# A change to a kernel

A Trainium2 kernel in raw Bass. Each change is traced through the code before it is run; then its result is given, and at the end why.

## The inputs

From the reference program:

~~~python
D_MODEL = 2048
BATCH = 1
SEQ = 512
DEPTH = 1
D_PLE = 256
RMS_EPS = 1e-6
POOL_WINDOWS = (2, 4, 8, 16)
N_POOL_GROUPS = 4
POOL_GROUP_DIM = 128
D_POOL = N_POOL_GROUPS * POOL_GROUP_DIM
N_HEADS = 12
QK_NOPE_DIM = 128
QK_ROPE_DIM = 64
QK_HEAD_DIM = QK_NOPE_DIM + QK_ROPE_DIM
V_HEAD_DIM = 128
Q_LORA_RANK = 512
KV_LORA_RANK = 512
D_ATTN = N_HEADS * V_HEAD_DIM
ROPE_THETA = 10000.0
Q_BLOCK = 128
D_MIX = D_POOL + D_ATTN
D_IN = D_POOL + Q_LORA_RANK + KV_LORA_RANK + QK_ROPE_DIM
PEER_HEADS = 8
PEER_N_KEYS = 128
PEER_N_EXPERTS = PEER_N_KEYS * PEER_N_KEYS
PEER_TOPK = 16
PEER_HALF_DIM = 128
PEER_QUERY_DIM = 2 * PEER_HALF_DIM
PEER_TOKEN_CHUNK = 128
PEER_V_SCALE = 0.5
kernel_name = "hymba_pool_mla_peer_block"
_drawn_inputs = setup_inputs
def setup_inputs(seed: int = 0) -> dict:
    key = jax.random.key(seed)
    ks = jax.random.split(key, 24)
    f32 = jnp.float32
    nrm = lambda k, shape, sc: jax.random.normal(k, shape, f32) * sc
    gain = lambda k, shape: 1.0 + 0.02 * jax.random.normal(k, shape, f32)
    L = DEPTH
    return {
        "x": jax.random.normal(ks[0], (BATCH, SEQ, D_MODEL), f32),
        "p": jax.random.normal(ks[1], (DEPTH, BATCH, SEQ, D_PLE), f32),
        "positions": jnp.broadcast_to(jnp.arange(SEQ, dtype=jnp.int32), (BATCH, SEQ)),
        "mix_norm_g": gain(ks[2], (L, D_MODEL)),
        "w_in": nrm(ks[3], (L, D_MODEL, D_IN), D_MODEL ** -0.5),
        "pool_w": nrm(ks[4], (L, N_POOL_GROUPS, POOL_GROUP_DIM, POOL_GROUP_DIM), POOL_GROUP_DIM ** -0.5),
        "pool_scale": gain(ks[5], (L, D_POOL)),
        "q_norm_g": gain(ks[6], (L, Q_LORA_RANK)),
        "w_uq": nrm(ks[7], (L, Q_LORA_RANK, N_HEADS * QK_HEAD_DIM), Q_LORA_RANK ** -0.5),
        "kv_norm_g": gain(ks[8], (L, KV_LORA_RANK)),
        "w_ukv": nrm(ks[9], (L, KV_LORA_RANK, N_HEADS * (QK_NOPE_DIM + V_HEAD_DIM)), KV_LORA_RANK ** -0.5),
        "w_o": nrm(ks[10], (L, D_MIX, D_MODEL), D_MIX ** -0.5),
        "ffn_norm_g": gain(ks[11], (L, D_MODEL)),
        "peer_wq": nrm(ks[12], (L, D_MODEL, PEER_HEADS * PEER_QUERY_DIM), D_MODEL ** -0.5),
        "peer_sub_keys": nrm(ks[13], (L, PEER_HEADS, 2, PEER_N_KEYS, PEER_HALF_DIM), PEER_HALF_DIM ** -0.5),
        "peer_u": nrm(ks[14], (L, PEER_N_EXPERTS, D_MODEL), D_MODEL ** -0.5),
        "peer_v": nrm(ks[15], (L, PEER_N_EXPERTS, D_MODEL), PEER_V_SCALE),
        "ple_norm_g": gain(ks[16], (L, D_MODEL)),
        "ple_w_gate": nrm(ks[17], (L, D_MODEL, D_MODEL), D_MODEL ** -0.5),
        "ple_w_proj": nrm(ks[18], (L, D_PLE, D_MODEL), D_PLE ** -0.5),
        "final_norm_g": gain(ks[19], (D_MODEL,)),
    }
def setup_inputs(seed=0):
    import zlib
    import numpy as np
    out = dict(_drawn_inputs(seed))
    spreads = {}
    factors = {'pool_scale': 18.488,
     'q_norm_g': 5.738,
     'kv_norm_g': 4.477,
     'ple_norm_g': 64.0,
     'final_norm_g': 8.472,
     'ffn_norm_g': 5.907}
    for name, (base, spread) in spreads.items():
        noise = np.random.default_rng([zlib.crc32(name.encode()), seed]).standard_normal(out[name].shape)
        drawn = base * np.exp(spread * noise) if base else spread * noise
        out[name] = __import__('jax').numpy.asarray(drawn.astype(out[name].dtype))
    for name, factor in factors.items():
        out[name] = (out[name] * factor).astype(out[name].dtype)
    return out
~~~

## The kernel

This version passes the check below. Parts that the changes do not touch are left out, as marked.

~~~python
from contextlib import ExitStack
import concourse.bass as bass
import numpy as np
from concourse import mybir
F32 = mybir.dt.float32
F32R = mybir.dt.float32r
BF16 = mybir.dt.bfloat16
U32 = mybir.dt.uint32
I32 = mybir.dt.int32
ALU = mybir.AluOpType
ACT = mybir.ActivationFunctionType
AX = mybir.AxisListType
P = 128
T = 512
D = 2048
DC = D // P
TC = T // P
EPS = 1e-6
HEADS = 12
LC = 512 // P
# ... lines 21 to 23 left out
PH = 8
TOPK = 16
NK = 128
HK = PH * TOPK
TD = 384
TCD = TD // P
# ... lines 30 to 36 left out
U_HEAD = U_V + N_V - 1
U_WO = U_HEAD + HEADS
U_WQ = U_WO + DC
# ... lines 40 to 48 stand in the diff
U_PROJ = U_PEER + N_PEER
U_GATE = U_PROJ + 2
C_IDENT, C_IOTA, C_MASK, C_DUP = 0, 128, 256, 384
# ... lines 52 to 62 stand in the diff
def build_block(nc, x_t, p_t, positions, gains, consts, rope_cols, pool_inv, w_in, pool_w, w_head, w_v,
                w_o, w_q, keys, u_t, u_rows, v, w_proj, w_gate, out_t):
    ctx = ExitStack()
# ... lines 66 to 72 stand in the diff
        raw = [at(f"raw{s}", 4 * K * s, [P, 8, P]) for s in range(2)]
        w_hi = [at(f"w_hi{s}", (8 + 8 * s) * K, [P, 16, P], F32R) for s in range(2)]
        w_lo = [at(f"w_lo{s}", (24 + 8 * s) * K, [P, 16, P], F32R) for s in range(2)]
        h_at, one, two, rest = 40 * K, 72 * K, 136 * K, 200 * K
# ... lines 77 to 82 left out
        ident = at("ident", rest, [P, P])
        iota = at("iota", rest + 512, [P, P])
        ones = at("ones", rest + K, [P, P])
# ... lines 86 to 92 stand in the diff
        row_inv = at("row_inv", rest + 2 * K + 704, [P, TC])
        rinv = at("rinv", rest + 3 * K, [P, T])
# ... lines 95 to 101 stand in the diff
        ident_r = at("ident_r", rest + 17 * K, [P, P], F32R)
        rinv_col = at("rinv_col", rest + 17 * K + 512, [P, 2])
# ... lines 104 to 129 left out
        carrier = at("carrier", one + 54 * K, [P, 1])
        cand = at("cand", one + 18 * K, [P, TC, TOPK, TOPK])
# ... lines 132 to 138 stand in the diff
        b_pos = at("b_pos", one + 50 * K + 256, [P, TC, TOPK], U32)
        pos_hl = [at(f"pos_hl{i}", one + 51 * K + 256 * i, [P, TC * TOPK], U32) for i in range(2)]
        b_exp = at("b_exp", one + 52 * K, [P, TC, TOPK])
# ... lines 142 to 157 stand in the diff
        h_pre = [at(f"h_pre{i}", one + 27 * K + (3 + i) * H, [P, TD]) for i in range(2)]
        row_acc = at("row_acc", one + 35 * K, [P, D])
# ... lines 160 to 168 left out
        bank = [ctx.enter_context(nc.psum_tensor(f"bank{i}", [P, T], F32)) for i in range(8)]
        def sem(name):
            return ctx.enter_context(nc.semaphore(name))
        raw_loaded = [sem(f"raw_loaded{s}") for s in range(2)]
        hi_ready = sem("hi_ready")
        lo_ready = sem("lo_ready")
# ... lines 175 to 222 left out
        s_done = sem("s_done")
# ... lines 224 to 250 stand in the diff
        dots_gelu, mix_ready = sem("dots_gelu"), sem("mix_ready")
# ... lines 252 to 254 left out
        x3_hi_ready, x3_ready, h3_sq = (sem(f"x3_{n}") for n in ("hi", "ready", "sq"))
        proj_done, act_proj_out, dve_proj_out = sem("proj_done"), sem("act_proj_out"), sem("dve_proj_out")
        gate_pre, gate_sig, gate_mul, h_end = (sem(f"gate_{n}") for n in ("pre", "sig", "mul", "end"))
# ... lines 258 to 264 stand in the diff
            return m if m or not par else GROUP
# ... lines 266 to 273 left out
        def chunk2(tensor, n):
            if isinstance(n, int):
# ... lines 276 to 282 stand in the diff
            return (U_PEER + 1 + k + par) % 2
        def spilled(n):
            return n * GROUP + GROUP - 1
        block = ctx.enter_context(nc.Block())
        @block.sync
        def _(sp):
            def load_unit(u, halves, parts=(0, 1)):
                for s in parts:
                    if not isinstance(u, int) or u > 0:
                        sp.wait_ge(lo_ready, 2 * u - 1 + s)
                    dst, src = halves(s)
                    sp.dma_start(dst, src).then_inc(raw_loaded[s], 16)
            def packed(w, n):
                return lambda s: (raw[s][:, :, :], w[n, :, 8 * s:8 * s + 8, :])
# ... lines 297 to 308 left out
            sp.dma_start(dup[:, :], consts[:, C_DUP:C_DUP + P]).then_inc(const_in, 16)
            sp.dma_start(rope_c[:, :], rope_cols).then_inc(const_in, 16)
            sp.dma_start(p_inv[:, :, :], pool_inv).then_inc(const_in, 16)
            sp.dma_start(pool_wt[:, :, :], pool_w).then_inc(const_in, 16)
            sp.dma_start(pos_i[:, :], positions.to_broadcast([P, T])).then_inc(const_in, 16)
# ... lines 314 to 318 left out
            for n in range(N_V):
                load_unit(U_V + n, packed(w_v, n))
            load_unit(U_HEAD + 1, head_w(1))
# ... lines 322 to 330 stand in the diff
            sp.dma_start(k_all[:, :, :], keys).then_inc(keys_in, 16)
            load_unit(U_WQ + 1, packed(w_q, 1))
            with sp.Fori(1, PH) as i:
# ... lines 334 to 375 stand in the diff
                peer_group(2 * g2, 0)
                peer_group(2 * g2 + 1, 1)
            peer_group(N_GROUPS - 2, 0)
            sp.wait_ge(row_done, 2 * ROWS)
            sp.dma_start(pt[:, :, :], p_t).then_inc(p_in, 16)
# ... lines 381 to 385 left out
            for i in range(DC // 2):
                sp.wait_ge(fin_ready, 2 * i + 2)
                sp.dma_start(out_t[:, 2 * i:2 * i + 2, :], proj[:, 2 * i:2 * i + 2, :]).then_inc(out_stored, 16)
            sp.wait_ge(out_stored, 16 * (DC // 2))
        @block.tensor
        def _(pe):
# ... lines 392 to 397 left out
            def unit(u, slot, out, x_hi, x_lo, before=None, quarter_done=None):
                for b in range(16):
# ... lines 400 to 403 left out
                    mm = passes(out, b, slot, x_hi(b), x_lo(b), b == 0, b == 15)
# ... lines 405 to 418 left out
            def unit_dense(u, slot, k, **more):
                unit(u, slot, tokens(bank[k][:, 0:TD]), dense_x2(x2_hi), dense_x2(x2_lo), **more)
# ... lines 421 to 555 left out
            def key_scores(n, k):
                pe.wait_ge(q_ready, n + 1)
                for t in range(TC):
                    mm = pe.matmul(bank[2 + k][:, t * P:(t + 1) * P], q_f[k][:, t * P:(t + 1) * P],
# ... lines 560 to 568 left out
            def spill(n, k, u, slot, quarter_done=None):
                if not isinstance(n, int) or n >= 2:
                    pe.wait_ge(spill_out, n - 1)
                unit_dense(u, slot, 4 + k, quarter_done=quarter_done)
# ... lines 573 to 584 left out
            pe.wait_ge(s_ready, 2 * PH - 2)
            key_scores(2 * PH - 1, 1)
            def sparse_rows(i):
                if i >= 2:
                    pe.wait_ge(rows_out, i - 1)
                for j in range(4):
                    out = bank[6 + i % 2][:, j * P:(j + 1) * P]
# ... lines 592 to 635 stand in the diff
                for j in range(4):
# ... lines 637 to 649 stand in the diff
                unit_dense(u, slot, b)
            def second_product(g, par, q, u, slot, first=False):
                if q == 0:
                    pe.wait_ge(e_ready, GROUP * g + GROUP)
                half_in(u, 0)
                half_in(u, 1)
                for c in range(4):
                    if not (first and q == 0):
                        pe.wait_ge(v_added, 16 * g + 4 * q - 3 + c)
                    for m in range(GROUP):
                        a = a_slot(m, par)
                        mm = passes(bank[2 + c][:, 0:TD], 4 * m + c, slot, a_hi[a][:, :], a_lo[a][:, :],
# ... lines 662 to 708 left out
        def _(act):
            def hi(u, slot, halves=(0, 1), n=8):
                for s in halves:
                    act.wait_ge(raw_loaded[s], 16 * u + 16)
                    if s == 0 and not (isinstance(u, int) and u < 2):
                        act.wait_ge(weights_used, u - 1)
                    act.activation(w_hi[slot][:, 8 * s:8 * s + n, :], raw[s][:, 0:n, :], ACT.Copy)\
                       .then_inc(hi_ready, 1)
            def alone():
                act.wait_ge(small_in, 16)
# ... lines 719 to 833 left out
            def spill(n, k, u):
                if not isinstance(n, int) or n >= 1:
                    alone()
                    act.wait_ge(spill_stored, 16 * n)
                act.wait_ge(weights_used, u + 1)
                act.activation(h_out[:, :], bank[4 + k][:, 0:TD], ACT.Copy).then_inc(spill_out, 1)
                act.wait_ge(spill_out, n + 1)
                act.dma_start(h_dram[n], h_out[:, :]).then_inc(spill_stored, 16)
# ... lines 842 to 859 left out
            score_out(2 * PH - 1, 1)
# ... lines 861 to 867 stand in the diff
                    rows_evict(2 * e + 1)
# ... lines 869 to 906 stand in the diff
            def gated_hi(j, a):
                act.wait_ge(e_gated, j + 1)
                act.activation(a_hi[a][:, :], h_a[:, :], ACT.Copy).then_inc(e_hi, 1)
# ... lines 910 to 912 left out
            def third_hi(c):
                act.wait_ge(v_added, 16 * (N_GROUPS - 1) + c + 1)
# ... lines 915 to 920 left out
            def peer_group(g, par, first=False, last=False):
# ... lines 922 to 937 left out
                for q in range(4):
                    k = 4 + q - (1 if last else 0)
                    hi(peer_unit(g, k), peer_slot(k, par))
# ... lines 941 to 948 stand in the diff
                peer_group(2 * g2, 0)
                peer_group(2 * g2 + 1, 1)
            act.wait_ge(row_done, ROWS)
# ... lines 952 to 957 left out
            for c in range(2):
                act.activation(pt_hi[:, c, :], pt[:, c, :], ACT.Copy).then_inc(p_hi, 1)
# ... lines 960 to 986 left out
        def _(dve):
            def lo(u, slot, halves=(0, 1), n=8):
                for s in halves:
                    dve.wait_ge(hi_ready, 2 * u + s + 1)
                    dve.tensor_tensor(w_lo[slot][:, 8 * s:8 * s + n, :], raw[s][:, 0:n, :],
                                      w_hi[slot][:, 8 * s:8 * s + n, :].bitcast(F32), ALU.subtract)\
                       .then_inc(lo_ready, 1)
# ... lines 994 to 1152 left out
            def step_by_step(done):
                k = [0]
                def step(ins, max_next=False):
                    k[0] += 1
                    ins.then_inc(topk_step, 1)
                    if max_next:
                        before_max(topk_step, done + k[0])
                    else:
                        dve.wait_ge(topk_step, done + k[0])
# ... lines 1162 to 1165 left out
            LOWEST = -3.0e38
            def top16(step, values, index, src, cut, n):
                for t in range(TC):
                    ins = dve.max(values[:, t, 0:8], src[:, t, 0:n])
                step(ins, max_next=True)
                for t in range(TC):
                    dve.max_index(index[:, t, 0:8], values[:, t, 0:8], src[:, t, 0:n])
                    ins = dve.match_replace(cut[:, t, 0:n], values[:, t, 0:8], src[:, t, 0:n], LOWEST)
                step(ins, max_next=True)
                for t in range(TC):
                    ins = dve.max(values[:, t, 8:16], cut[:, t, 0:n])
                step(ins, max_next=True)
                for t in range(TC):
                    ins = dve.max_index(index[:, t, 8:16], values[:, t, 8:16], cut[:, t, 0:n])
# ... lines 1180 to 1190 left out
            def keys_and_gates(step, hd):
                dve.tensor_tensor(b_exp[:, :, :], b_v[:, :, :], b_v[:, :, 0:1].to_broadcast([P, TC, TOPK]),
                                  ALU.subtract).then_inc(gate_in, 1)
                flat = b_pos[:, :, :].rearrange("p t k -> p (t k)")
                dve.tensor_scalar(pos_hl[0][:, :], flat, 4, None, ALU.logical_shift_right)
                step(dve.tensor_scalar(pos_hl[1][:, :], flat, 15, None, ALU.bitwise_and))
                for p in range(2):
# ... lines 1198 to 1217 stand in the diff
            lo(U_WQ + 2, U_WQ % 2)
            query_out(1, 1, U_WQ + 1)
            with dve.Fori(1, PH) as i:
                u = 4 * i + U_WQ - 2
                step, k = step_by_step(PER_TOPK * (i - 1))
# ... lines 1223 to 1229 left out
                query_out(2 * i + 1, 1, u + 2)
                lo(u + 4, U_WQ % 2)
# ... lines 1232 to 1246 stand in the diff
                dve.wait_ge(row_in[b], 16 * loads)
                dve.scalar_tensor_tensor(row[b][:, :], row[b][:, :], 1.0, x_rows[:, :], ALU.mult, ALU.mult,
                                         accum_out=column(dots, k)).then_inc(row_done, 1)
            def row_mix(k, b, loads):
                dve.wait_ge(row_in[b], 16 * loads)
                dve.wait_ge(row_done, k + ROWS)
# ... lines 1253 to 1288 stand in the diff
                    scores = h_pre[par]
                else:
                    dve.wait_ge(weights_used, u + 1)
                    scores = bank[b]
                dve.tensor_tensor(h_s[:, :], scores[:, 0:TD], rinv[:, 0:TD], ALU.mult).then_inc(e_scaled, 1)
# ... lines 1294 to 1301 stand in the diff
                dve.tensor_tensor(a_lo[a][:, :], h_a[:, :], a_hi[a][:, :].bitcast(F32), ALU.subtract)\
# ... lines 1303 to 1306 left out
            def add_acc(i):
                dve.wait_ge(acc_turned, i + 1)
                hc = h[:, 4 * i:4 * i + 4, TD:T]
                dve.tensor_tensor(hc, tokens(bank[6 + i % 2][:, :]), hc, ALU.add).then_inc(acc_added, 1)
            def peer_group(g, g2, par, first=False, last=False, rows=lambda s: None, turn=False):
# ... lines 1312 to 1341 left out
                for q in range(4):
                    k = 3 + q - (1 if last else 0)
                    lo(peer_unit(g, k + 1), peer_slot(k + 1, par), halves=(0,))
                    for c in range(4):
# ... lines 1346 to 1350 left out
                        dve.tensor_tensor(hc, bank[2 + c][:, 0:TD], hc, ALU.add).then_inc(v_added, 1)
# ... lines 1352 to 1359 left out
            def third_lo(c):
                dve.wait_ge(x3_hi_ready, c + 1)
# ... lines 1362 to 1377 stand in the diff
                peer_group(2 * g2, g2, 0, rows=dots_of(2 * g2))
# ... lines 1379 to 1381 left out
            dve.tensor_tensor(mix[:, :], mix[:, :], gate_rows[:, :], ALU.mult).then_inc(mix_ready, 1)
# ... lines 1383 to 1404 left out
            def gate_out(n, k, more=True):
# ... lines 1406 to 1412 left out
                dve.tensor_tensor(chunk(h, n), chunk(h, n), g_mul[:, :], ALU.add).then_inc(h_end, 1)
# ... lines 1414 to 1420 left out
            for c in range(DC):
                dve.scalar_tensor_tensor(proj[:, c, :], h[:, c, :],
                                         gain[:, G_FIN - C_GAIN + c:G_FIN - C_GAIN + c + 1], rinv[:, :],
# ... lines 1424 to 1429 stand in the diff
                    pool.wait_ge(pool_step, c - 1)
                pool.tensor_tensor(x_acc[:, :], sq_x[:, 0, :] if c == 1 else x_acc[:, :], sq_x[:, c, :], ALU.add)\
                    .then_inc(pool_step, 1)
            steps = [0]
            def win_do(ins):
                steps[0] += 1
                ins.then_inc(win_step, 1)
                pool.wait_ge(win_step, steps[0])
            for g, w in enumerate(WINDOWS):
# ... lines 1439 to 1449 left out
                pool.tensor_tensor(z[:, 9 + g, :], win[i][:, :], z[:, 9 + g, :], ALU.subtract).then_inc(pooled, 1)
# ... lines 1451 to 1456 left out
            with pool.Fori(1, HEADS // 2) as i:
# ... lines 1458 to 1512 stand in the diff
                pool.wait_ge(h3_sq, c + 1)
                pool.wait_ge(acc_step, ACC + c + 1)
                pool.tensor_tensor(acc[:, :], acc[:, :], sq_h[c % 2][:, :], ALU.add).then_inc(acc_step, 1)
# ... lines 1516 to 1526 left out
    return c
# ... lines 1528 to 1534 stand in the diff
def kernel(x, p, positions, mix_norm_g, w_in, pool_w, pool_scale, q_norm_g, w_uq, kv_norm_g, w_ukv, w_o,
# ... lines 1536 to 1575 left out
~~~

## The check

Each version is built for the chip and then run in the instruction-level simulator with its race detector on. The run must end, and the outputs must be finite and agree with the reference within bounds. A version can fail by a data race, a semaphore race, a deadlock, NaN or inf, wrong values, a read of memory that it has not written, or a refusal by the build. The simulator fills memory that was never written with NaN and refuses most reads of bytes that still belong to an earlier tile.

## Change 1, to the kernel above

~~~diff
--- before.py
+++ after.py
@@ -40,9 +40,7 @@
 GROUP = 4
 N_GROUPS = NK // GROUP
 U_ALONE = U_WQ + 2 * PH + 2 * (PH - 1)
-ALONE = 7
-ALONE_POOL = 3
-U_BLOCK = U_ALONE + ALONE
+ALONE = N_GROUPS - 2 * (PH - 1)
 U_PEER = U_WQ + 2 * PH + N_GROUPS
 PER_GROUP = 7
 N_PEER = PER_GROUP * N_GROUPS
@@ -52,11 +50,10 @@
 C_GAIN = 512
 G_MIX, G_FFN, G_PLE, G_FIN, G_Q, G_KV, G_POOL = (C_GAIN + o for o in (0, 16, 32, 48, 64, 68, 72))
 N_GAIN = 76
-TB = 32
-N_TB = TD // TB
-OH = 8
+PUTS = TCD * TOPK
+N_ZERO = 24
 ROWS = HK
-EARLY = ALONE - ALONE_POOL + N_TB
+EARLY = 16
 PER_G = 8
 G_DOT = (ROWS - EARLY) // PER_G
 G_MIX = ROWS // PER_G
@@ -66,7 +63,9 @@
     with ctx:
         base = (nc.sbuf_base + 63) // 64 * 64
         h_dram = nc.dram_tensor("spilled_scores", (N_GROUPS, P, TD), F32, kind="Internal").ap()
-        g_dram = nc.dram_tensor("gate_matrix", (N_TB, P, NK, TB), F32, kind="Internal").ap()
+        g_cells = nc.dram_tensor("gate_matrix", (NK * NK * TD, 1), F32, kind="Internal").ap()
+        g_zero = g_cells.rearrange("(n p c) a -> n p (c a)", n=N_ZERO, p=P)
+        g_groups = g_cells.rearrange("(g i j t) a -> g j i (t a)", g=N_GROUPS, i=GROUP, j=P)
         def at(name, offset, shape, dtype=F32):
             return nc.alloc_sbuf_tensor_at(name, shape, dtype, offset=base + offset)
         K = 1024
@@ -86,7 +85,7 @@
         ident_b = at("ident_b", rest + K + 512, [P, P], BF16)
         mask_b = at("mask_b", rest + K + 768, [P, P], BF16)
         gain = at("gain", rest + 2 * K, [P, N_GAIN])
-        rope_c = at("rope_c", rest + 2 * K + 320, [P, 2])
+        rope_c = at("rope_c", rest + 2 * K + 320, [P, 2 + TCD])
         p_inv = at("p_inv", rest + 2 * K + 352, [P, 4, 16])
         neg_max = at("neg_max", rest + 2 * K + 640, [P, TC])
         row_sum = at("row_sum", rest + 2 * K + 672, [P, TC])
@@ -95,7 +94,8 @@
         table = at("table", rest + 5 * K, [P, T])
         acc = table
         x_rows = at("x_rows", rest + 7 * K, [P, D])
-        expert = at("expert", rest + 15 * K, [P, ROWS], U32)
+        zeros = x_rows
+        expert = at("expert", rest + 15 * K, [P, PH, TOPK], U32)
         gate_rows = at("gate_rows", rest + 15 * K + 512, [P, ROWS])
         dots = at("dots", rest + 16 * K, [P, ROWS])
         mix = at("mix", rest + 16 * K + 512, [P, ROWS])
@@ -132,7 +132,10 @@
         cand_cut = at("cand_cut", one + 22 * K, [P, TC, TOPK * TOPK])
         pick = [at(f"pick{i}", one + (26 + 4 * i) * K, [P, TC * TOPK, TOPK]) for i in range(2)]
         picked = [at(f"picked{i}", one + (34 + 4 * i) * K, [P, TC * TOPK, TOPK]) for i in range(2)]
-        sel = [at(f"sel{i}", one + (42 + 2 * i) * K, [P, TC, PH, TOPK]) for i in range(3)]
+        pair = [at(f"pair{i}", one + 42 * K + 256 * i, [P, TC, TOPK]) for i in range(2)]
+        pair_e = at("pair_e", one + 42 * K + 512, [P, TC, TOPK])
+        gates_all = at("gates_all", one + 59 * K, [P, TC, PH, TOPK])
+        cell = at("cell", one + 61 * K, [P, TCD, PH, TOPK], U32)
         t_v = [at(f"t_v{i}", one + 48 * K + 256 * i, [P, TC, TOPK]) for i in range(2)]
         t_i = [at(f"t_i{i}", one + 49 * K + 256 * i, [P, TC, TOPK], U32) for i in range(2)]
         b_v = at("b_v", one + 50 * K, [P, TC, TOPK])
@@ -142,16 +145,11 @@
         b_sum = at("b_sum", one + 52 * K + 256, [P, TC])
         b_inv = at("b_inv", one + 52 * K + 320, [P, TC])
         t_if = [at(f"t_if{i}", one + 53 * K + 256 * i, [P, TC, TOPK]) for i in range(2)]
-        hk_t = [at(f"hk_t{i}", one + 2 * K * i, [P, TD]) for i in range(3)]
-        one_i = [at(f"one_i{i}", one + (6 + 4 * i) * K, [P, OH, NK]) for i in range(2)]
-        one_g = [at(f"one_g{i}", one + (14 + 4 * i) * K, [P, OH, NK]) for i in range(2)]
-        one_j = [at(f"one_j{i}", one + (22 + 4 * i) * K, [P, OH, NK]) for i in range(2)]
-        g_blk = [at(f"g_blk{i}", one + (30 + 16 * i) * K, [P, NK, TB]) for i in range(2)]
-        h_out = at("h_out", one + 62 * K, [P, TD])
+        h_out = at("h_out", one + 62 * K + 512, [P, TD])
         H = TD * 4
         a_hi = [at(f"a_hi{i}", one + H * i, [P, TD], F32R) for i in range(5)]
         a_lo = [at(f"a_lo{i}", one + H * (5 + i), [P, TD], F32R) for i in range(5)]
-        g_tile = [at(f"g_tile{i}", one + (15 + 6 * i) * K, [P, N_TB, GROUP, TB]) for i in range(2)]
+        g_tile = [at(f"g_tile{i}", one + (15 + 6 * i) * K, [P, GROUP, TD]) for i in range(2)]
         h_s = at("h_s", one + 27 * K, [P, TD])
         h_g = at("h_g", one + 27 * K + H, [P, TD])
         h_a = at("h_a", one + 27 * K + 2 * H, [P, TD])
@@ -224,27 +222,19 @@
         s_ready = sem("s_ready")
         topk_step = sem("topk_step")
         pick_ready = sem("pick_ready")
-        picked_ready = sem("picked_ready")
         gate_in = sem("gate_in")
         gate_exp = sem("gate_exp")
         spill_out = sem("spill_out")
         spill_stored = sem("spill_stored")
         h_in = [sem(f"h_in{i}") for i in range(2)]
-        hk_turned = sem("hk_turned")
-        hk_ready = sem("hk_ready")
-        oh_i = sem("oh_i")
-        oh_g = sem("oh_g")
-        oh_j = sem("oh_j")
-        g_done = sem("g_done")
-        g_out = sem("g_out")
-        g_stored = [sem(f"g_stored{i}") for i in range(2)]
+        zeros_made, zeros_stored = sem("zeros_made"), sem("zeros_stored")
+        gates_put = sem("gates_put")
         g_in = [sem(f"g_in{i}") for i in range(2)]
         e_scaled, e_gelu, e_gated, e_hi, e_ready = (
             sem(f"e_{n}") for n in ("scaled", "gelu", "gated", "hi", "ready"))
         v_done = sem("v_done")
         v_added = sem("v_added")
         rows_made, rows_out, col_made = sem("rows_made"), sem("rows_out"), sem("col_made")
-        expert_ready = sem("expert_ready")
         row_in = [sem(f"row_in{i}") for i in range(4)]
         row_done = sem("row_done")
         acc_zero = sem("acc_zero")
@@ -258,7 +248,7 @@
         end_sq = sem("end_sq")
         fin_ready = sem("fin_ready")
         out_stored = sem("out_stored")
-        PER_TOPK = 20
+        PER_TOPK = 22
         ROPE_STEPS = 11
         ACC = DC + 1
         def a_slot(m, par):
@@ -276,7 +266,7 @@
                 return tensor[:, :, n, :]
             return tensor[:, :, bass.ds(n, 1), :].rearrange("p t a k -> p t (a k)")
         def row_loads(k):
-            return k // 2 + 1 if k < EARLY else (k - EARLY) // 4 + 1 + (EARLY // 2 if k % 4 < 2 else 0)
+            return k // 4 + 1
         def peer_unit(g, k):
             return g * PER_GROUP + U_PEER + 1 + k
         def peer_slot(k, par):
@@ -322,9 +312,16 @@
             sp.wait_ge(pool_mixed, 4)
             for i in range(4):
                 sp.dma_start(h[:, 4 * i:4 * i + 4, :], x_t[:, 4 * i:4 * i + 4, :]).then_inc(x_again, 16)
+            sp.wait_ge(zeros_made, 1)
+            def clear(n):
+                sp.dma_start(g_zero[n], zeros[:, :]).then_inc(zeros_stored, 16)
             with sp.Fori(2, HEADS) as n:
                 load_unit(n + U_HEAD, head_w(n))
-            with sp.Fori(0, DC) as n:
+                clear(n - 2)
+            with sp.Fori(0, N_ZERO - HEADS + 2) as n:
+                load_unit(n + U_WO, packed(w_o, n))
+                clear(n + HEADS - 2)
+            with sp.Fori(N_ZERO - HEADS + 2, DC) as n:
                 load_unit(n + U_WO, packed(w_o, n))
             load_unit(U_WQ, packed(w_q, 0))
             sp.wait_ge(weights_used, U_WQ)
@@ -334,42 +331,30 @@
                 for k in range(2):
                     load_unit(4 * i + U_WQ - 2 + 2 * k, packed(w_q, 2 * i + k))
                     load_unit(4 * i + U_WQ - 1 + 2 * k, packed(u_t, spilled(2 * i - 2 + k)))
-            for n in range(ALONE + 2):
-                load_unit(U_ALONE + n, packed(u_t, spilled(2 * (PH - 1) + n)))
-            def store_block(b, s):
-                sp.wait_ge(g_out, (TB // OH) * 2 * (b + 1))
-                sp.dma_start(g_dram[b], g_blk[s][:, :, :]).then_inc(g_stored[s], 16)
-            with sp.Fori(0, N_TB // 2 - 2) as b2:
-                for s in range(2):
-                    load_unit(2 * b2 + s + U_BLOCK + 2, packed(u_t, spilled(2 * b2 + s + 2 * (PH - 1) + ALONE + 2)))
-                    store_block(2 * b2 + s, s)
-            load_unit(U_PEER - 1, packed(u_t, spilled(N_GROUPS - 1)))
-            store_block(N_TB - 4, 0)
+            with sp.Fori(0, ALONE) as n:
+                load_unit(n + U_ALONE, packed(u_t, spilled(n + 2 * (PH - 1))))
             for n in range(3):
                 load_unit(U_PEER + n, packed(u_t, n))
-                store_block(N_TB - 3 + n, (n + 1) % 2)
-            for s in range(2):
-                sp.wait_ge(g_stored[s], 16 * (N_TB // 2))
             sp.wait_ge(spill_stored, 16 * N_GROUPS)
+            def load_pre(g, par):
+                sp.dma_start(h_pre[par][:, :], h_dram[g]).then_inc(h_in[par], 16)
             def load_g(g, par):
-                sp.dma_start(g_tile[par][:, :, :, :],
-                             g_dram[:, :, bass.ds(g * GROUP, GROUP), :].rearrange("b j i t -> j b i t")
-                             ).then_inc(g_in[par], 16)
-                sp.dma_start(h_pre[par][:, :], h_dram[g]).then_inc(h_in[par], 16)
+                sp.dma_start(g_tile[par][:, :, :], g_groups[g]).then_inc(g_in[par], 16)
+                load_pre(g, par)
             def peer_group(g, par, first=False, last=False):
                 if not first:
                     for m in range(1, GROUP - 1):
                         load_unit(peer_unit(g, m - 1), packed(u_t, g * GROUP + m))
                 if first:
                     load_unit(peer_unit(g, 2), packed(u_t, (g + 1) * GROUP))
-                    load_g(g + 1, 1 - par)
                 elif not last:
                     sp.wait_ge(e_gated, GROUP * g)
                     load_g(g + 1, 1 - par)
                     load_unit(peer_unit(g, 2), packed(u_t, (g + 1) * GROUP))
                 for q in range(4):
                     load_unit(peer_unit(g, 3 + q - (1 if last else 0)), v_part(g, q))
-            load_g(0, 0)
+            load_pre(0, 0)
+            load_pre(1, 1)
             peer_group(0, 0, first=True)
             peer_group(1, 1)
             with sp.Fori(1, N_GROUPS // 2 - 1) as g2:
@@ -592,44 +577,19 @@
                     pe.matmul(out, x2_hi[:, TCD, 4 * i + j, :], ident_r[:, :], start=True, stop=False)
                     mm = pe.matmul(out, x2_lo[:, TCD, 4 * i + j, :], ident_r[:, :], start=False, stop=True)
                 mm.then_inc(rows_made, 1)
-            def alone(e):
-                spill(2 * (PH - 1) + e, e % 2, U_ALONE + e, (U_ALONE + e) % 2)
+            def alone(e, k):
+                spill(e + 2 * (PH - 1), k, e + U_ALONE, (U_ALONE + k) % 2)
             sparse_rows(0)
             sparse_rows(1)
-            alone(0)
+            alone(0, 0)
             sparse_rows(2)
             sparse_rows(3)
             pe.wait_ge(s_ready, 2 * PH - 1)
             pe.matmul(bank[2][:, 0:2], rinv[:, TD:T], ident[:, 0:2], start=True, stop=True).then_inc(col_made, 1)
-            for e in range(1, ALONE_POOL + 1):
-                alone(e)
-            pe.wait_ge(topk_step, PER_TOPK * PH)
-            pe.wait_ge(s_ready, 2 * PH)
-            pe.wait_ge(col_made, 2)
-            for i in range(3):
-                for t in range(TCD):
-                    mm = pe.transpose(bank[i][:, t * P:(t + 1) * P],
-                                      sel[i][:, t, :, :].rearrange("p h k -> p (h k)"), ident[:, :])
-                mm.then_inc(hk_turned, 1)
-            for e in range(ALONE_POOL + 1, ALONE):
-                alone(e)
-            def g_group(q, s, first=False):
-                pe.wait_ge(oh_g, q + 1)
-                pe.wait_ge(oh_j, q + 1)
-                for half in range(2):
-                    out = bank[6 + half]
-                    if not first:
-                        pe.wait_ge(g_out, 2 * q - 1 + half)
-                    for t in range(4):
-                        o = 4 * half + t
-                        mm = pe.matmul(out[:, t * P:(t + 1) * P], one_j[s][:, o, :], one_g[s][:, o, :],
-                                       start=True, stop=True)
-                    mm.then_inc(g_done, 1)
-            def g_block(b, k):
-                n = b + 2 * (PH - 1) + ALONE
-                spill(n, (ALONE + k) % 2, b + U_BLOCK, (U_BLOCK + k) % 2, quarter_done=groups(b))
-            def groups(b):
-                return lambda e: g_group(b * (TB // OH) + e, e % 2, first=isinstance(b, int) and b == 0 and e == 0)
+            alone(1, 1)
+            with pe.Fori(1, ALONE // 2) as e2:
+                for k in range(2):
+                    alone(2 * e2 + k, k)
             def turn_acc(i):
                 if i >= 2:
                     pe.wait_ge(acc_added, i - 1)
@@ -637,13 +597,7 @@
                     c = 4 * i + j
                     mm = pe.transpose(bank[6 + i % 2][:, j * P:(j + 1) * P], row_acc[:, c * P:(c + 1) * P], ident[:, :])
                 mm.then_inc(acc_turned, 1)
-            g_block(0, 0)
-            g_block(1, 1)
-            with pe.Fori(1, N_TB // 2 - 1) as b2:
-                for k in range(2):
-                    g_block(2 * b2 + k, k)
-            g_block(N_TB - 2, 0)
-            unit_dense(U_PEER, U_PEER % 2, 0, quarter_done=groups(N_TB - 1))
+            unit_dense(U_PEER, U_PEER % 2, 0)
             def first_product(u, slot, b, scaled):
                 if scaled is not None:
                     pe.wait_ge(e_scaled, scaled)
@@ -861,7 +815,8 @@
             def rows_evict(i):
                 act.wait_ge(rows_made, i + 1)
                 act.activation(x_rows[:, 4 * P * i:4 * P * (i + 1)], bank[6 + i % 2][:, :], ACT.Copy).then_inc(rows_out, 1)
-            for e in range(ALONE):
+            act.wait_ge(zeros_stored, 16 * N_ZERO)
+            for e in range(4):
                 hi(U_ALONE + e + 1, (U_ALONE + e + 1) % 2)
                 if e < 2:
                     rows_evict(2 * e)
@@ -869,38 +824,14 @@
                 if e == 1:
                     act.wait_ge(col_made, 1)
                     act.activation(rinv_col[:, :], bank[2][:, 0:2], ACT.Copy).then_inc(col_made, 1)
-                if e == ALONE_POOL - 1:
+                if e == 2:
                     gates(PH - 1)
                 spill(2 * (PH - 1) + e, e % 2, U_ALONE + e)
-                if e == ALONE_POOL:
-                    for i in range(3):
-                        act.wait_ge(hk_turned, i + 1)
-                        act.activation(hk_t[i][:, :], bank[i][:, 0:TD], ACT.Copy).then_inc(hk_ready, 1)
-            def g_evict(b, s, q):
-                for half in range(2):
-                    act.wait_ge(g_done, 2 * ((TB // OH) * b + q) + half + 1)
-                    t0 = OH * q + 4 * half
-                    act.activation(g_blk[s][:, :, t0:t0 + 4].rearrange("p i t -> p t i"),
-                                   bank[6 + half][:, :].rearrange("p (t i) -> p t i", i=NK), ACT.Copy)\
-                       .then_inc(g_out, 1)
-            def g_block(b, s, last=False):
-                g_evict(b, s, 0)
-                hi(b + U_BLOCK + 1, (U_BLOCK + 1 + s) % 2, halves=(0,))
-                g_evict(b, s, 1)
-                hi(b + U_BLOCK + 1, (U_BLOCK + 1 + s) % 2, halves=(1,))
-                g_evict(b, s, 2)
-                if not last:
-                    spill(b + 2 * (PH - 1) + ALONE, (ALONE + s) % 2, b + U_BLOCK)
-                g_evict(b, s, 3)
-            for s in range(2):
-                g_block(s, s)
-            with act.Fori(1, N_TB // 2 - 1) as b2:
-                for s in range(2):
-                    act.wait_ge(g_stored[s], 16 * b2)
-                    g_block(2 * b2 + s, s)
-            for s in range(2):
-                act.wait_ge(g_stored[s], 16 * (N_TB // 2 - 1))
-                g_block(N_TB - 2 + s, s, last=s == 1)
+            with act.Fori(2, ALONE // 2) as e2:
+                for k in range(2):
+                    hi(2 * e2 + k + U_ALONE + 1, (U_ALONE + k + 1) % 2)
+                    spill(2 * e2 + k + 2 * (PH - 1), k, 2 * e2 + k + U_ALONE)
+            hi(U_PEER + 1, (U_PEER + 1) % 2)
             def gelu(j):
                 act.wait_ge(e_scaled, j + 1)
                 act.activation(h_g[:, :], h_s[:, :], ACT.Gelu_apprx_tanh).then_inc(e_gelu, 1)
@@ -941,8 +872,6 @@
                     if last:
                         for c in range(4 * q, 4 * q + 4):
                             third_hi(c)
-            for s in range(2):
-                act.wait_ge(g_stored[s], 16 * (N_TB // 2))
             peer_group(0, 0, first=True)
             peer_group(1, 1)
             with act.Fori(1, G_DOT // 2) as g2:
@@ -1198,20 +1127,36 @@
                     dve.tensor_tensor(pick[p][:, :, :], pos_hl[p][:, :].unsqueeze(2).to_broadcast([P, TC * TOPK, TOPK]),
                                       iota[:, None, 0:TOPK].to_broadcast([P, TC * TOPK, TOPK]), ALU.is_equal)\
                        .then_inc(pick_ready, 1)
+                dve.wait_ge(pick_ready, 2 * hd + 2)
+                for p in range(2):
+                    ins = dve.tensor_tensor(
+                        picked[p][:, :, :].rearrange("p (t k) m -> p t k m", t=TC),
+                        pick[p][:, :, :].rearrange("p (t k) m -> p t k m", t=TC),
+                        t_if[p][:, :, :].unsqueeze(2).to_broadcast([P, TC, TOPK, TOPK]), ALU.mult)
+                step(ins)
+                for p in range(2):
+                    ins = dve.tensor_reduce(pair[p][:, :, :], picked[p][:, :, :].rearrange("p (t k) m -> p t k m", t=TC),
+                                            AX.X, ALU.add)
+                step(ins)
                 dve.wait_ge(gate_exp, hd + 1)
                 step(dve.tensor_reduce(b_sum[:, :], b_exp[:, :, :], AX.X, ALU.add))
                 step(dve.reciprocal(b_inv[:, :], b_sum[:, :]))
-                def chosen(i):
+                def of_head(tensor):
                     if isinstance(hd, int):
-                        return sel[i][:, :, hd, :]
-                    return sel[i][:, :, bass.ds(hd, 1), :].rearrange("p t a k -> p t (a k)")
-                step(dve.tensor_tensor(chosen(2), b_exp[:, :, :], b_inv[:, :].unsqueeze(2).to_broadcast([P, TC, TOPK]),
-                                       ALU.mult))
-                dve.wait_ge(picked_ready, 2 * hd + 2)
-                for p in range(2):
-                    ins = dve.tensor_reduce(chosen(p), picked[p][:, :, :].rearrange("p (t k) m -> p t k m", t=TC),
-                                            AX.X, ALU.add)
-                step(ins)
+                        return tensor[:, :, hd, :]
+                    return tensor[:, :, bass.ds(hd, 1), :].rearrange("p t a k -> p t (a k)")
+                def expert_of_head():
+                    if isinstance(hd, int):
+                        return expert[:, hd, :]
+                    return expert[:, bass.ds(hd, 1), :].rearrange("p a k -> p (a k)")
+                dve.tensor_tensor(of_head(gates_all), b_exp[:, :, :], b_inv[:, :].unsqueeze(2).to_broadcast([P, TC, TOPK]),
+                                  ALU.mult)
+                step(dve.scalar_tensor_tensor(pair_e[:, :, :], pair[0][:, :, :], float(NK), pair[1][:, :, :],
+                                              ALU.mult, ALU.add))
+                dve.tensor_copy(expert_of_head(), pair_e[:, TCD, :])
+                step(dve.scalar_tensor_tensor(of_head(cell), pair_e[:, 0:TCD, :], float(TD),
+                                              rope_c[:, 2:2 + TCD].unsqueeze(2).to_broadcast([P, TCD, TOPK]),
+                                              ALU.mult, ALU.add))
             lo(U_WQ + 1, (U_WQ + 1) % 2)
             inverse(3, rinv, D)
             query_out(0, 0, U_WQ)
@@ -1232,15 +1177,17 @@
                 keys_and_gates(step, i - 1)
                 assert k[0] == PER_TOPK
             step, k = step_by_step(PER_TOPK * (PH - 1))
+            lo(U_ALONE + 1, (U_ALONE + 1) % 2)
             half_topk(step, 2 * PH - 2, 0)
+            lo(U_ALONE + 2, U_ALONE % 2)
             half_topk(step, 2 * PH - 1, 1)
+            lo(U_ALONE + 3, (U_ALONE + 1) % 2)
             best_pairs(step)
+            lo(U_ALONE + 4, U_ALONE % 2)
             keys_and_gates(step, PH - 1)
-            def sparse(i):
-                return sel[i][:, TCD, :, :].rearrange("p h k -> p (h k)")
-            dve.scalar_tensor_tensor(expert[:, :], sparse(0), float(NK), sparse(1), ALU.mult, ALU.add)\
-               .then_inc(expert_ready, 1)
-            dve.tensor_copy(gate_rows[:, :], sparse(2)).then_inc(expert_ready, 1)
+            assert k[0] == PER_TOPK
+            lo(U_ALONE + 5, (U_ALONE + 1) % 2)
+            dve.tensor_copy(gate_rows[:, :], gates_all[:, TCD, :, :].rearrange("p h k -> p (h k)"))
             def column(tensor, k):
                 return tensor[:, k:k + 1] if isinstance(k, int) else tensor[:, bass.ds(k, 1)]
             def row_dot(k, b, loads):
@@ -1253,36 +1200,11 @@
                 dve.scalar_tensor_tensor(row_acc[:, :], row[b][:, :], column(mix, k), row_acc[:, :],
                                          ALU.mult, ALU.add).then_inc(row_done, 1)
             dve.wait_ge(rows_out, 4)
-            dve.wait_ge(lo_ready, 2 * (U_ALONE + ALONE_POOL) + 2)
-            lo(U_ALONE + 4, (U_ALONE + 4) % 2)
-            for k in range(3):
-                lo(U_ALONE + 5 + k, (U_ALONE + 5 + k) % 2)
-                row_dot(k, k % 2, row_loads(k))
-            row_dot(3, 1, row_loads(3))
-            def one_hots(q, s, first=False):
-                o = [P, OH, NK]
-                if not first:
-                    dve.wait_ge(oh_g, q - 1)
-                dve.tensor_tensor(one_i[s][:, :, :], iota[:, None, :].to_broadcast(o),
-                                  hk_t[0][:, bass.ds(OH * q, OH)].unsqueeze(2).to_broadcast(o), ALU.is_equal)\
-                   .then_inc(oh_i, 1)
-                if not first:
-                    dve.wait_ge(g_done, 2 * q - 2)
-                dve.tensor_tensor(one_j[s][:, :, :], iota[:, None, :].to_broadcast(o),
-                                  hk_t[1][:, bass.ds(OH * q, OH)].unsqueeze(2).to_broadcast(o), ALU.is_equal)\
-                   .then_inc(oh_j, 1)
-            dve.wait_ge(hk_ready, 3)
-            def g_block(b, s, first=False, loads=None):
-                for e in range(TB // OH):
-                    one_hots((TB // OH) * b + e, e % 2, first=first and e < 2)
-                    if e in (1, 2):
-                        lo(b + U_BLOCK + 1, (U_BLOCK + 1 + s) % 2, halves=(e - 1,))
-                row_dot(b + 4, s, (b + 4 - s) // 2 + 1 if isinstance(b, int) else loads)
-            g_block(0, 0, first=True)
-            g_block(1, 1)
-            with dve.Fori(1, N_TB // 2) as b2:
-                for s in range(2):
-                    g_block(2 * b2 + s, s, loads=b2 + 3)
+            for k in range(EARLY - 2):
+                lo(U_ALONE + 6 + k, (U_ALONE + k) % 2)
+                row_dot(k, k % 4, row_loads(k))
+            for k in range(EARLY - 2, EARLY):
+                row_dot(k, k % 4, row_loads(k))
             def scale(j, m, par, n, u=None, b=None):
                 if m == GROUP - 1:
                     dve.wait_ge(h_in[par], 16 * n + 16)
@@ -1294,8 +1216,7 @@
             def gate(j, m, par, n):
                 dve.wait_ge(e_gelu, j + 1)
                 dve.wait_ge(g_in[par], 16 * n + 16)
-                dve.tensor_tensor(h_a[:, :].rearrange("p (b t) -> p b t", t=TB),
-                                  h_g[:, :].rearrange("p (b t) -> p b t", t=TB), g_tile[par][:, :, m, :], ALU.mult)\
+                dve.tensor_tensor(h_a[:, :], h_g[:, :], g_tile[par][:, m, :], ALU.mult)\
                    .then_inc(e_gated, 1)
                 a = a_slot(m, par)
                 dve.wait_ge(e_hi, j + 1)
@@ -1362,16 +1283,13 @@
                 dve.scalar_tensor_tensor(x2_lo[:, :, c, :], tokens(h[:, c, :]),
                                          gain[:, G_PLE - C_GAIN + c:G_PLE - C_GAIN + c + 1],
                                          x2_hi[:, :, c, :].bitcast(F32), ALU.mult, ALU.subtract).then_inc(x3_ready, 1)
-            for s in range(2):
-                dve.wait_ge(g_stored[s], 16 * (N_TB // 2))
             acc_clear()
             dve.memset(row_acc[:, :], 0.0).then_inc(acc_zero, 1)
             def dots_of(g):
-                return lambda s: row_dot(g * PER_G + EARLY + s, s % 4,
-                                         g * (PER_G // 4) + s // 4 + 1 + (EARLY // 2 if s % 4 < 2 else 0))
+                return lambda s: row_dot(g * PER_G + EARLY + s, s % 4, g * (PER_G // 4) + (EARLY + s) // 4 + 1)
             def mixes_of(g):
                 return lambda s: row_mix(g * PER_G - (G_DOT * PER_G - s), s % 4,
-                                         g * (PER_G // 4) + s // 4 + 1 + (EARLY // 2 if s % 4 < 2 else 0))
+                                         g * (PER_G // 4) + (EARLY + s) // 4 + 1)
             peer_group(0, 0, 0, first=True, rows=dots_of(0))
             peer_group(1, 0, 1, rows=dots_of(1))
             with dve.Fori(1, G_DOT // 2) as g2:
@@ -1424,6 +1342,7 @@
                                          ALU.mult, ALU.mult).then_inc(fin_ready, 1)
         @block.gpsimd
         def _(pool):
+            pool.memset(zeros[:, :], 0.0).then_inc(zeros_made, 1)
             for c in range(1, DC):
                 pool.wait_ge(sq_ready, c + 1)
                 if c > 1:
@@ -1458,55 +1377,38 @@
                 for k in range(2):
                     pool.wait_ge(mixed, 2 * i + k - 1)
                     copy_v(2 * i + k, k)
-            def keys(hd):
-                for p in range(2):
-                    pool.wait_ge(pick_ready, 2 * hd + p + 1)
-                    pool.tensor_tensor(
-                        picked[p][:, :, :].rearrange("p (t k) m -> p t k m", t=TC),
-                        pick[p][:, :, :].rearrange("p (t k) m -> p t k m", t=TC),
-                        t_if[p][:, :, :].unsqueeze(2).to_broadcast([P, TC, TOPK, TOPK]), ALU.mult)\
-                        .then_inc(picked_ready, 1)
-            with pool.Fori(0, PH - 1) as hd:
-                keys(hd)
-            for u in range(U_ALONE + 1, U_ALONE + ALONE_POOL + 1):
-                for s in range(2):
-                    pool.wait_ge(hi_ready, 2 * u + s + 1)
-                    pool.wait_ge(lo_ready, 2 * u + s)
-                    pool.tensor_tensor(w_lo[u % 2][:, 8 * s:8 * s + 8, :], raw[s][:, :, :],
-                                       w_hi[u % 2][:, 8 * s:8 * s + 8, :].bitcast(F32), ALU.subtract)\
-                        .then_inc(lo_ready, 1)
-            keys(PH - 1)
-            def gated(q, s, first=False):
-                pool.wait_ge(oh_i, q + 1)
-                if not first:
-                    pool.wait_ge(g_done, 2 * q - 2)
-                pool.tensor_tensor(one_g[s][:, :, :], one_i[s][:, :, :],
-                                   hk_t[2][:, bass.ds(OH * q, OH)].unsqueeze(2).to_broadcast([P, OH, NK]), ALU.mult)\
-                    .then_inc(oh_g, 1)
+            def put_gates(hd, t, k):
+                if t == 0 and k == 0:
+                    pool.wait_ge(topk_step, PER_TOPK * (hd + 1))
+                    if hd:
+                        pool.wait_ge(gates_put, 16 * PUTS * hd)
+                pool.indirect_dma_start(g_cells, bass.IndirectOffsetOnAxis(ap=cell[:, t, hd, k:k + 1], axis=0),
+                                        gates_all[:, t, hd, k:k + 1], None, compute_op=ALU.add).then_inc(gates_put, 16)
             def load_row(k):
-                b = k % 2 if k < EARLY else k % 4
-                if k < EARLY + 2:
-                    before = k - 2
-                elif k < EARLY + 4:
-                    before = -1
-                else:
-                    before = k - 4
-                if before >= 0:
-                    pool.wait_ge(row_done, before + 1)
+                b = k % 4
+                if k >= 4:
+                    pool.wait_ge(row_done, k - 3)
+                hd, j = divmod(k % ROWS, TOPK)
                 pool.indirect_dma_start(row[b][:, :], None, u_rows if k < ROWS else v,
-                                        bass.IndirectOffsetOnAxis(ap=expert[:, k % ROWS:k % ROWS + 1], axis=0))\
+                                        bass.IndirectOffsetOnAxis(ap=expert[:, hd, j:j + 1], axis=0))\
                     .then_inc(row_in[b], 16)
-            pool.wait_ge(expert_ready, 1)
+            pool.wait_ge(zeros_stored, 16 * N_ZERO)
+            for hd in range(PH - 1):
+                for t in range(TCD):
+                    for k in range(TOPK):
+                        put_gates(hd, t, k)
+            pool.wait_ge(topk_step, PER_TOPK * PH)
             pool.wait_ge(rows_out, 4)
-            for k in range(6):
+            for k in range(4):
                 load_row(k)
-            for q in range(TD // OH):
-                gated(q, q % 2, first=q < 2)
-                b, e = divmod(q, TB // OH)
-                if b and e == 0 and b + 5 < EARLY:
-                    load_row(b + 5)
-            for s in range(2):
-                pool.wait_ge(g_stored[s], 16 * (N_TB // 2))
+            for t in range(TCD):
+                for k in range(TOPK):
+                    put_gates(PH - 1, t, k)
+                    if k % 4 == 3 and t * 4 + k // 4 + 4 < EARLY:
+                        load_row(t * 4 + k // 4 + 4)
+            pool.wait_ge(gates_put, 16 * PUTS * PH)
+            for par in range(2):
+                pool.dma_start(g_tile[par][:, :, :], g_groups[par]).then_inc(g_in[par], 16)
             for k in range(EARLY, 2 * ROWS):
                 load_row(k)
             for c in range(DC):
@@ -1528,7 +1430,7 @@
 def _rope_columns():
     freq = np.float32(10000.0) ** (-np.arange(0, 64, 2, dtype=np.float32) / np.float32(64))
     phase = np.repeat(np.array([np.pi / 2, np.pi / 2, np.pi, 0.0]), 32)
-    return np.stack([np.tile(freq, 4), phase], 1).astype(np.float32)
+    return np.concatenate([np.stack([np.tile(freq, 4), phase], 1), np.arange(TD).reshape(TCD, P).T], 1).astype(np.float32)
 def _pool_inverse():
     t = np.arange(16)
     return np.broadcast_to(np.stack([1.0 / np.minimum(t + 1, w) for w in WINDOWS])[None], (P, 4, 16)).astype(np.float32)
~~~

### Trace

1. The diff, in order.
 - Constants: `ALONE = 18`. `U_BLOCK`, `TB`, `OH` and `N_TB` go; `PUTS = 48`, `N_ZERO = 24`, `EARLY = 16`.
 - DRAM: `g_dram` becomes `g_cells`, viewed as `g_zero` and `g_groups`.
 - SBUF: `rope_c` widens, `zeros` aliases `x_rows`, `expert` is reshaped, and `pair`, `pair_e`, `gates_all`, `cell` are added. `h_out` moves and `g_tile` is reshaped.
 - Semaphores: `zeros_made`, `zeros_stored`, `gates_put` are added. The one-hot semaphores, `picked_ready` and `expert_ready` go. `PER_TOPK` is 22.
 - SP: clears inside the head and `w_o` loops, one loop of alone units, `load_pre`.
 - PE: `alone(e, k)` in a loop; one-hot matmuls gone.
 - ACT: wait on `zeros_stored`, four unrolled alone steps with `gates(PH - 1)` at `e == 2`, then a loop.
 - DVE: picked products and pair sums in `keys_and_gates`; `lo` calls between the last head's top-k parts; row dots.
 - Pool: memset of `zeros`, `put_gates`, row loads, `g_tile` loads.
 - Host: `rope_cols` gains token numbers.

2. Unit numbers. `U_ALONE = U_WQ + 16 + 14 = U_WQ + 30` and `U_PEER = U_WQ + 48 = U_ALONE + 18`. The 18 alone units run from U_ALONE to U_PEER - 1 and spill scores 14 to 31. SP's `Fori(0, ALONE)` covers them. PE runs 0 and 1 unrolled, then pairs 1 to 8, which is 2 to 17. The counts agree.

3. Clears. `Fori(2, 12)` issues `clear(0..9)` and `Fori(0, 14)` issues `clear(10..23)`, then `Fori(14, 16)` finishes `w_o`. That is 24 clears. 128*128*384/(24*128) = 2048, the width of `zeros`. ACT waits `zeros_stored` for 384 before `rows_evict` overwrites `x_rows`, and Pool waits for it before the first put. Both demand every increment. Whether another tensor uses those bytes earlier is in left-out lines.

4. Cell index. `pair_e = 128 i + j` and `cell = 384 pair_e + t`, at most 6291455, below 2^24, so exact in fp32. `g_groups` reads `(g i j t)` with the same strides. The added `rope_c` columns hold token 128 c + p at partition p, column c, which fits. `rope_c` takes 5*4 = 20 bytes of the 32 before `p_inv`.

5. Can two accumulating puts hit one cell while both are in flight? Within one head a token's 16 pairs are distinct, and different tokens give different cells. Across heads, `pool.wait_ge(gates_put, 16 * PUTS * hd)` runs when exactly 48*hd puts were issued, so it demands all of them. The Trainium skill warns that an accumulating DMA beside another access of the same bytes loses additions; this wait separates the heads.

6. Step count. `keys_and_gates` had 5 steps: `pos_hl[1]`, `b_sum`, `b_inv`, gates, reduce. It now has `pos_hl[1]`, picked, pair, `b_sum`, `b_inv`, `pair_e`, `cell`: 7. So 20 + 2 = 22, and the assertions hold. `gates_all` and `expert` are written ahead of the stepped `cell` instruction on the same queue, and the Vector queue is strict FIFO.

7. Space in `one`: `pair` and `pair_e` occupy 42K to 42K+768; `gates_all` 59K to 61K; `cell` 61K to 62K+512; `h_out` 62K+512 to 64K. These touch without overlap. Row buffer addresses are left out.

8. Row numbers: `dots_of` gives k = 8g + 16 + s and load 2g + (16 + s)//4 + 1 = k//4 + 1, matching Pool's `b = k % 4`. Mix numbering with G_DOT = 14 gives the same.

9. The last head's schedule on ACT. Trips of `for e in range(4)`:
 - e = 0: `hi(U_ALONE + 1)`, evictions 0 and 1, spill 14.
 - e = 1: `hi(U_ALONE + 2)`, evictions 2 and 3, `col_made`, spill 15.
 - e = 2: `hi(U_ALONE + 3)`, `gates(PH - 1)`, spill 16.
 - e = 3: `hi(U_ALONE + 4)`, spill 17.
 `Fori(2, 9)` then gives `hi(U_ALONE + 5)` to `hi(U_ALONE + 18)`.

10. The same stretch on DVE. The head loop's last trip, i = 7, has u = U_WQ + 26, so its `lo(u + 4)` is unit U_ALONE. Then, printed in order: `lo(U_ALONE + 1)`, `half_topk`, `lo(U_ALONE + 2)`, `half_topk`, `lo(U_ALONE + 3)`, `best_pairs`, `lo(U_ALONE + 4, U_ALONE % 2)`, `keys_and_gates(step, PH - 1)`.

11. Can `lo(U_ALONE + 4)` start? It executes `dve.wait_ge(hi_ready, 2 * u + s + 1)`, with u = U_ALONE + 4 and s = 0: 2*U_ALONE + 9. Each `hi` adds two from unit 0 on. After ACT's `hi(U_ALONE + 3)` the count is 2*(U_ALONE + 4) = 2*U_ALONE + 8. The missing increment is the first half of `hi(U_ALONE + 4)`, which ACT issues at e = 3, after `gates(7)`.

12. What does `gates(7)` need? Its body is left out. `keys_and_gates` publishes the exponent's input by `.then_inc(gate_in, 1)` on the subtraction into `b_exp`, and later waits `gate_exp` for hd + 1. The semaphore pair is the handshake around ACT's exponential, so `gates(7)` must wait for `gate_in` = 8. That eighth increment is the first instruction of `keys_and_gates(step, 7)`, which DVE reaches only after `lo(U_ALONE + 4)`.

13. The cycle: ACT at e = 2 waits for DVE's `gate_in`; DVE waits for `hi_ready`, which only ACT's e = 3 raises. Could another engine break it? No other printed line increments `gate_in` or `hi_ready`. The removed code avoided this: Pool did the `lo` of units U_ALONE + 1 to + 3, and DVE went to `keys_and_gates(PH - 1)` without first taking `lo(U_ALONE + 4)`. Both queues execute in order, so the block holds on every schedule.

14. Consequences of the stop: Pool waits for topk_step 176, PE for the `lo` of U_ALONE + 4, and SP for `lo_ready`. Nothing proceeds.

15. Weighing. Addresses, indices, scatter ordering and row numbering close on the printed lines. The ACT/DVE wait cycle in the last head is certain given that the exponential waits for its input, and it occurs before any scatter of head 7. The left-out placement lines leave a small chance of an earlier memory fault. The forecast is a hang.

Verdict before the run: it deadlocks (chance of passing: 4 in 100).

### Result

The version deadlocked.

~~~text
DeadlockException: Deadlock detected!
simulate(): machine quiescent with 17 timeline(s) still parked — deadlock:
  core 0 I-11446: parked on SemWait { wait: SyncWait { sync_type: semaphore, id: 162, ant_name: Some("topk_step"), wait_mode: sem_ge_imm, wait_value: Some(176), wait_reg: None }, receive_overhead_ns: 8 }
  core 0 I-12707: parked on SemWait { wait: SyncWait { sync_type: semaphore, id: 103, ant_name: Some("lo_ready"), wait_mode: sem_ge_reg, wait_value: None, wait_reg: Some("SP_tmp_442") }, receive_overhead_ns: 0 }
  core 0 I-12781: parked on SemWait { wait: SyncWait { sync_type: semaphore, id: 166, ant_name: Some("spill_out"), wait_mode: sem_ge_reg, wait_value: None, wait_reg: Some("PE_tmp_3046") }, receive_overhead_ns: 12 }
  core 0 I-6601: parked on SemWait { wait: SyncWait { sync_type: semaphore, id: 164, ant_name: Some("gate_in"), wait_mode: sem_ge_imm, wait_value: Some(8), wait_reg: None }, receive_overhead_ns: 8 }
  core 0 I-8450: parked on SemWait { wait: SyncWait { sync_type: semaphore, id: 102, ant_name: Some("hi_ready"), wait_mode: sem_ge_imm, wait_value: Some(157), wait_reg: None }, receive_overhead_ns: 7 }
[cut]
~~~

## Trying a fix

Step 13 found this cycle: `gate_in` 8 is ACT's `gates(PH - 1)`, and `hi_ready` 157 is DVE's `lo(U_ALONE + 4, U_ALONE % 2)`, so `U_ALONE` is 74. The message is cut. That call must follow `keys_and_gates`; moving it keeps ACT's order.

~~~diff
--- before.py
+++ after.py
@@ -1184,6 +1184,6 @@
             lo(U_ALONE + 3, (U_ALONE + 1) % 2)
             best_pairs(step)
+            keys_and_gates(step, PH - 1)
             lo(U_ALONE + 4, U_ALONE % 2)
-            keys_and_gates(step, PH - 1)
             assert k[0] == PER_TOPK
             lo(U_ALONE + 5, (U_ALONE + 1) % 2)
~~~

DVE now raises `gate_in` to 8 before it needs `hi(U_ALONE + 4)`. ACT can finish `gates(7)`, spill 16 and issue that half, whose load needs only the `lo` of U_ALONE + 3. Unit order and the 22 steps stay. The stop hid the last head's puts, the row loads and the first `g_tile` loads; their printed waits close, but the addresses of the row buffers are left out. A pass is more likely than a second fault. Chance of passing: 75 in 100.

The patched version stopped with an error in the simulator.

~~~text
RuntimeError: Attempt to update semaphore #173 g_in0 but it's being used by a software dma
~~~

### A second try, on top of the first

The run shows that the first fault is gone and that it hid another. The new message names `g_in0`, semaphore 173: a software DMA uses it, and something else tries to update it. In the change, Pool loads `g_tile[par]` for groups 0 and 1 with `.then_inc(g_in[par], 16)`, which the Trainium skill calls SWDGE. For group 2 SP's `load_g` adds 16 to `g_in[0]` through its hardware queue, after `e_gated` 4; the refused update is likely that one. The Pool lines of the change set it off, and `g_in[1]` has the same slip. A repair can give each semaphore one kind of DMA. SP can wait for all `16 * PUTS * PH` = 6144 of `gates_put` and issue both loads itself, which leaves every `g_in` count as DVE expects. A second semaphore would also need another wait in `gate`.

~~~diff
--- before.py
+++ after.py
@@ -356,4 +356,7 @@
             load_pre(0, 0)
             load_pre(1, 1)
+            sp.wait_ge(gates_put, 16 * PUTS * PH)
+            for par in range(2):
+                sp.dma_start(g_tile[par][:, :, :], g_groups[par]).then_inc(g_in[par], 16)
             peer_group(0, 0, first=True)
             peer_group(1, 1)
@@ -1408,6 +1411,4 @@
                         load_row(t * 4 + k // 4 + 4)
             pool.wait_ge(gates_put, 16 * PUTS * PH)
-            for par in range(2):
-                pool.dma_start(g_tile[par][:, :, :], g_groups[par]).then_inc(g_in[par], 16)
             for k in range(EARLY, 2 * ROWS):
                 load_row(k)
~~~

All printed updates of `g_in` now come from SP. Its new wait cannot close a cycle: Pool's puts need only `topk_step` 176 and `row_done` up to 12, and DVE reaches both with units that SP loads earlier. Each wait demands every put, so the tiles read finished cells. If the refused update was SP's for group 2, the run had already passed the puts and group 0's gates. The later groups and the final values remain unseen. Chance of passing: 84 in 100.

The patched version passed the check.

The run confirms that both faults are gone (the patched version was not run on a chip). The patch cures them, but SP loads group 0's remaining units only after every put. "That call must follow `keys_and_gates`" is too strong: only the `gate_in` subtraction had to precede it, or ACT's `gates` could have come later. "need only `topk_step` 176 and `row_done` up to 12" is false: Pool also waits for `zeros_stored`, `rows_out` 4 and earlier heads' `gates_put`.

## Why change 1 failed

Each queue runs in order, so two engines stop when each waits for an increment that stands later in the other's queue; this rule comes from the code. Before the change DVE took `lo(U_ALONE + 4, ...)` only after `keys_and_gates(step, PH - 1)`, while Pool split the three units before it.

The second rule is inferred from the simulator's refusal and from the patch that passed: a semaphore that a software DMA increments must not also be incremented by a hardware-queue DMA. The message does not name the refused update, and no run shows what a chip would do with it. Before the change SP alone loaded `g_tile`.

A chip would hang on the first fault as well (not run); the skill's hang page lists unsatisfiable semaphore waits as a cause.

The trace in hindsight. The forecast of a hang was right for the right cause. Steps 11 to 13 decided it, and the result bears them out.

Step 14 has one false phrase: "PE for the `lo` of U_ALONE + 4". PE is parked on `spill_out`. By the code, the loop's `alone` for e = 4 spills n = 18 and first waits `spill_out` for n - 1 = 17, which only the spill of 16 gives, and ACT has that after `gates(PH - 1)`. PE never starts unit U_ALONE + 4.

Step 12 inferred the body of `gates` from left-out lines; the parked `gate_in` wait settles it. The trace did not examine which engines' DMAs increment `g_in`, the second fault, although both the Pool lines and SP's `load_g` are printed in the diff.

To carry over. When work split between engines is reassigned to one in-order queue, list each engine's waits in program order around every two-way handshake, and check that no wait that stands before an engine's own half needs an increment the other engine issues after its half. When a DMA moves to another queue, check also who else increments its semaphore.
